# Ordering of the weight-quarter buffers among Pool, Vector, Scalar and the sync queue in the paired projection, and the schedule of the modulation-weight loads

A Trainium2 kernel in raw Bass, reviewed for correctness before it was run.

## The reference

~~~python
import math
import jax
import jax.numpy as jnp
from jax import lax
import numpy as np
D_MODEL = 1024
BATCH = 1
SEQ = 128
DEPTH = 2
DEC_BATCH = 1
DEC_SEQ = 512
PAST_LEN = 128
GRID_W = 64
D_A = D_MODEL
FOURIER_GROUPS = 4
FOURIER_GROUP_DIM = D_A // FOURIER_GROUPS
D_B = D_MODEL
CONV_K = 3
FC_IN = 2 * D_A + 4 * D_B
SSD_EXPAND = 2
SSD_D_INNER = SSD_EXPAND * D_MODEL
SSD_HEAD_DIM = 64
SSD_HEADS = SSD_D_INNER // SSD_HEAD_DIM
SSD_GROUPS = 8
SSD_D_STATE = 128
SSD_CONV_DIM = SSD_D_INNER + 2 * SSD_GROUPS * SSD_D_STATE
SSD_IN = SSD_D_INNER + SSD_CONV_DIM + 2 * SSD_HEADS
CHUNK = 128
EPS = 1e-6
kernel_name = "hybrid_fourier_shortconv_ssd_diffusion_step"
def rmsnorm(x, g):
    xf = x.astype(jnp.float32)
    y = xf * lax.rsqrt(jnp.mean(xf * xf, axis=-1, keepdims=True) + EPS)
    return (y * g.astype(jnp.float32)).astype(x.dtype)
def dwconv3(u, w, rows, row_len):
    bsz, L, C = u.shape
    ug = u.reshape(bsz, rows, row_len, C)
    up = jnp.pad(ug, ((0, 0), (0, 0), (1, 1), (0, 0)))
    y = up[:, :, :-2] * w[0] + up[:, :, 1:-1] * w[1] + up[:, :, 2:] * w[2]
    return y.reshape(bsz, L, C)
def fc_mixer(h, w_in, conv_w, w_out, rows, row_len):
    bsz, L, _ = h.shape
    proj = h @ w_in
    u_a, z_a, b_b, c_b, v_b, z_b = jnp.split(proj, 6, axis=-1)
    ua = u_a.astype(jnp.float32).reshape(bsz, L, FOURIER_GROUPS, FOURIER_GROUP_DIM)
    y_a = jnp.fft.fftn(ua, axes=(1, 3), norm="ortho").real.reshape(bsz, L, D_A).astype(h.dtype)
    y_a = y_a * jax.nn.silu(z_a)
    y_b = b_b * dwconv3(c_b * v_b, conv_w, rows, row_len)
    y_b = y_b * jax.nn.silu(z_b)
    return jnp.concatenate([y_a, y_b], axis=-1) @ w_out
def ssd_scan(x, dt, a, b_in, c_in, h0):
    bsz, L, H, P = x.shape
    G, N = b_in.shape[2], b_in.shape[3]
    R = H // G
    nc = L // CHUNK
    xd = (x * dt[..., None]).reshape(bsz, nc, CHUNK, G, R, P)
    la_cum = jnp.cumsum((dt * a).reshape(bsz, nc, CHUNK, G, R), axis=2)
    bc = b_in.reshape(bsz, nc, CHUNK, G, N)
    cc = c_in.reshape(bsz, nc, CHUNK, G, N)
    causal = jnp.tril(jnp.ones((CHUNK, CHUNK), dtype=bool))[None, None, :, :, None, None]
    seg = la_cum[:, :, :, None] - la_cum[:, :, None, :]
    decay = jnp.exp(jnp.where(causal, seg, -jnp.inf))
    cb = jnp.einsum('bclgn,bcsgn->bclsg', cc, bc)
    y_diag = jnp.einsum('bclsgr,bcsgrp->bclgrp', decay * cb[..., None], xd)
    decay_to_end = jnp.exp(la_cum[:, :, -1:] - la_cum)
    st = jnp.einsum('bclgn,bclgr,bclgrp->bcgrpn', bc, decay_to_end, xd)
    chunk_decay = jnp.exp(la_cum[:, :, -1])
    def step(hc, inp):
        st_c, dec_c = inp
        return hc * dec_c[..., None, None] + st_c, hc
    h_final, h_in = lax.scan(step, h0.reshape(bsz, G, R, P, N),
                             (jnp.swapaxes(st, 0, 1), jnp.swapaxes(chunk_decay, 0, 1)))
    h_in = jnp.swapaxes(h_in, 0, 1)
    y_off = jnp.einsum('bclgn,bcgrpn,bclgr->bclgrp', cc, h_in, jnp.exp(la_cum))
    y = (y_diag + y_off).reshape(bsz, L, H, P)
    return y, h_final.reshape(bsz, H, P, N)
def ssd_mixer(h, w_in, conv_w, conv_b, dt_bias, a_log, d_skip, norm_g, w_out, h0_f, h0_b):
    bsz, L, _ = h.shape
    proj = h @ w_in
    z = proj[..., :SSD_D_INNER]
    xbc = proj[..., SSD_D_INNER:SSD_D_INNER + SSD_CONV_DIM]
    dt_raw = proj[..., SSD_D_INNER + SSD_CONV_DIM:]
    xbc = jax.nn.silu(dwconv3(xbc, conv_w, 1, L) + conv_b).astype(jnp.float32)
    xs = xbc[..., :SSD_D_INNER].reshape(bsz, L, SSD_HEADS, SSD_HEAD_DIM)
    bs = xbc[..., SSD_D_INNER:SSD_D_INNER + SSD_GROUPS * SSD_D_STATE].reshape(bsz, L, SSD_GROUPS, SSD_D_STATE)
    cs = xbc[..., SSD_D_INNER + SSD_GROUPS * SSD_D_STATE:].reshape(bsz, L, SSD_GROUPS, SSD_D_STATE)
    dt = jax.nn.softplus(dt_raw.astype(jnp.float32).reshape(bsz, L, 2, SSD_HEADS)
                         + dt_bias.astype(jnp.float32))
    a = -jnp.exp(a_log.astype(jnp.float32))
    y_f, hf = ssd_scan(xs, dt[:, :, 0], a[0], bs, cs, h0_f.astype(jnp.float32))
    flip = lambda t: jnp.flip(t, axis=1)
    y_b, hb = ssd_scan(flip(xs), flip(dt[:, :, 1]), a[1], flip(bs), flip(cs), h0_b.astype(jnp.float32))
    y = y_f + flip(y_b) + d_skip.astype(jnp.float32)[:, None] * xs
    y = y.reshape(bsz, L, SSD_D_INNER) * jax.nn.silu(z.astype(jnp.float32))
    yg = y.reshape(bsz, L, SSD_GROUPS, SSD_D_INNER // SSD_GROUPS)
    yg = yg * lax.rsqrt(jnp.mean(yg * yg, axis=-1, keepdims=True) + EPS)
    y = yg.reshape(bsz, L, SSD_D_INNER) * norm_g.astype(jnp.float32)
    return y.astype(h.dtype) @ w_out, hf.astype(h.dtype), hb.astype(h.dtype)
def trunk(x, cond, rows, row_len, h0, w_mod, b_mod, norm_g, fc_w_in, fc_conv_w, fc_w_out,
          ssd_w_in, ssd_conv_w, ssd_conv_b, ssd_dt_bias, ssd_a_log, ssd_d, ssd_norm_g,
          ssd_w_out, final_norm_g):
    cond_act = jax.nn.silu(cond)
    states = []
    for layer in range(DEPTH):
        shift, scale, gate = jnp.split(cond_act @ w_mod[layer] + b_mod[layer], 3, axis=-1)
        hm = rmsnorm(x, norm_g[layer]) * (1 + scale[:, None]) + shift[:, None]
        i = layer // 2
        if layer % 2 == 0:
            out = fc_mixer(hm, fc_w_in[i], fc_conv_w[i], fc_w_out[i], rows, row_len)
        else:
            out, hf, hb = ssd_mixer(hm, ssd_w_in[i], ssd_conv_w[i], ssd_conv_b[i], ssd_dt_bias[i],
                                    ssd_a_log[i], ssd_d[i], ssd_norm_g[i], ssd_w_out[i],
                                    h0[:, i, 0], h0[:, i, 1])
            states.append(jnp.stack([hf, hb], axis=1))
        x = x + gate[:, None] * out
    return rmsnorm(x, final_norm_g), jnp.stack(states, axis=1)
def setup_inputs(seed: int = 0) -> dict:
    key = jax.random.key(seed)
    ks = jax.random.split(key, 24)
    nrm = lambda k, shape, s: jax.random.normal(k, shape, jnp.float32) * s
    ne = (DEPTH + 1) // 2
    no = DEPTH // 2
    dt0 = jnp.exp(jax.random.uniform(ks[14], (no, 2, SSD_HEADS), jnp.float32,
                                     minval=math.log(1e-3), maxval=math.log(1e-1)))
    return {
        "x_prompt": nrm(ks[0], (BATCH, SEQ, D_MODEL), 1.0),
        "x_sample": nrm(ks[1], (DEC_BATCH, DEC_SEQ, D_MODEL), 1.0),
        "state_ssm": nrm(ks[2], (DEC_BATCH, no, 2, SSD_HEADS, SSD_HEAD_DIM, SSD_D_STATE), 0.3),
        "c": nrm(ks[3], (DEC_BATCH, D_MODEL), 1.0),
        "c_ctx": nrm(ks[4], (D_MODEL,), 1.0),
        "w_mod": nrm(ks[5], (DEPTH, D_MODEL, 3 * D_MODEL), D_MODEL ** -0.5),
        "b_mod": nrm(ks[6], (DEPTH, 3 * D_MODEL), 0.02),
        "norm_g": 1.0 + nrm(ks[7], (DEPTH, D_MODEL), 0.02),
        "fc_w_in": nrm(ks[8], (ne, D_MODEL, FC_IN), D_MODEL ** -0.5),
        "fc_conv_w": nrm(ks[9], (ne, CONV_K, D_B), CONV_K ** -0.5),
        "fc_w_out": nrm(ks[10], (ne, D_A + D_B, D_MODEL), (D_A + D_B) ** -0.5),
        "ssd_w_in": nrm(ks[11], (no, D_MODEL, SSD_IN), D_MODEL ** -0.5),
        "ssd_conv_w": nrm(ks[12], (no, CONV_K, SSD_CONV_DIM), CONV_K ** -0.5),
        "ssd_conv_b": nrm(ks[13], (no, SSD_CONV_DIM), 0.02),
        "ssd_dt_bias": dt0 + jnp.log(-jnp.expm1(-dt0)),
        "ssd_a_log": jnp.log(jax.random.uniform(ks[15], (no, 2, SSD_HEADS), jnp.float32, minval=1.0, maxval=16.0)),
        "ssd_d": 1.0 + nrm(ks[16], (no, SSD_HEADS), 0.1),
        "ssd_norm_g": 1.0 + nrm(ks[17], (no, SSD_D_INNER), 0.02),
        "ssd_w_out": nrm(ks[18], (no, SSD_D_INNER, D_MODEL), SSD_D_INNER ** -0.5),
        "final_norm_g": 1.0 + nrm(ks[19], (D_MODEL,), 0.02),
    }
def reference(x_prompt, x_sample, state_ssm, c, c_ctx, w_mod, b_mod, norm_g, fc_w_in, fc_conv_w,
              fc_w_out, ssd_w_in, ssd_conv_w, ssd_conv_b, ssd_dt_bias, ssd_a_log, ssd_d,
              ssd_norm_g, ssd_w_out, final_norm_g):
    params = (w_mod, b_mod, norm_g, fc_w_in, fc_conv_w, fc_w_out, ssd_w_in, ssd_conv_w,
              ssd_conv_b, ssd_dt_bias, ssd_a_log, ssd_d, ssd_norm_g, ssd_w_out, final_norm_g)
    h0_ctx = jnp.zeros((x_prompt.shape[0],) + state_ssm.shape[1:], x_prompt.dtype)
    y_prompt, new_state_ssm = trunk(x_prompt, c_ctx[None, :], 1, x_prompt.shape[1], h0_ctx, *params)
    rows = x_sample.shape[1] // GRID_W
    y_sample, _ = trunk(x_sample, c, rows, GRID_W, state_ssm, *params)
    return (y_prompt, y_sample, new_state_ssm)
_drawn_inputs = setup_inputs
def setup_inputs(seed=0):
    import zlib
    import numpy as np
    out = dict(_drawn_inputs(seed))
    spreads = {}
    factors = {'ssd_d': 4.353, 'ssd_norm_g': 6.856, 'final_norm_g': 2.801}
    for name, (base, spread) in spreads.items():
        noise = np.random.default_rng([zlib.crc32(name.encode()), seed]).standard_normal(out[name].shape)
        drawn = base * np.exp(spread * noise) if base else spread * noise
        out[name] = jnp.asarray(drawn.astype(out[name].dtype))
    for name, factor in factors.items():
        out[name] = (out[name] * factor).astype(out[name].dtype)
    return out
~~~

## The kernel before

This version passed the check below.

Parts that the change does not touch are left out, as marked.

~~~python
from contextlib import ExitStack
import concourse.bass as bass
from concourse import mybir
F32 = mybir.dt.float32
F32R = mybir.dt.float32r
ALU = mybir.AluOpType
ACT = mybir.ActivationFunctionType
P = 128
D = 1024
KT = D // P
LAT, CTX = 512, 128
TOK = LAT + CTX
NT = TOK // P
SEGS = ((0, LAT), (LAT, TOK))
HALF = TOK // 2
FC_IN = 6 * D
UNIT = 1024
RING = 4
EPS = 1e-6
N_PLAIN = 4
PAIRS = range(2, 24)
PARTS = 7
N_OUT = 16
OUT0 = 160
IN1 = OUT0 + N_OUT
G = 8
UPG = 6
OUT1 = IN1 + G * UPG
UNITS = OUT1 + N_OUT
SKIPPED = OUT0 // 4 - 1
HEADS = 32
DI = 2048
SSD_IN = 6208
# ... lines 34 to 41 left out
def build_step(nc, A, outs):
    y_prompt, y_sample, new_state = outs
    mod_scr = nc.dram_tensor("mod_scr", (4, 2, D), F32, kind="Internal").ap()
    x1_scr = nc.dram_tensor("x1_scr", (P, NT * D), F32, kind="Internal").ap()
    l_scr = nc.dram_tensor("l_scr", (64, TOK), F32, kind="Internal").ap()
    y_scr = nc.dram_tensor("y_scr", (P, 16, TOK), F32, kind="Internal").ap()
# ... lines 48 to 52 left out
    with ctx:
        def sb(name, shape, dt=F32):
            return ctx.enter_context(nc.sbuf_tensor(name, shape, dt))
        def sem(name):
            return ctx.enter_context(nc.semaphore(name))
        PS = ctx.enter_context(nc.psum_tensor("PS", [P, 8, 512], F32))
# ... lines 59 to 80 left out
        with nc.sbuf_tensor("under", [P, 20480], F32), nc.sbuf_tensor("s_ops", [P, 5120], F32R) as s_ops:
            pass
        NBIG = 26500
# ... lines 84 to 110 left out
        HG = 129
# ... lines 112 to 179 left out
        GTW = 206
        GT = take(G, GTW)
        CPG = take(G, 16)
# ... lines 183 to 229 left out
        half_landed = [sem(f"half_landed{k}") for k in range(2)]
        w_sums = sem("w_sums")
        s_done, s_hi = sem("s_done"), sem("s_hi")
        modw_landed = [sem(f"modw_landed{t}") for t in range(2)]
# ... lines 234 to 334 left out
        RING_STEPS = (list(range(8)) + list(range(16, 24)), list(range(8, 16)) + list(range(24, 32)))
        SPLITS = (list(range(24)), RING_STEPS[1])
        SPLIT_BASE = (0, len(SPLITS[0]))
        TAIL = (range(8, 16), range(0, 8))
# ... lines 339 to 409 left out
        OUT_TILES = {2: 22, 4: 23, 9: 24, 10: 25, 11: 26, 12: 27, 13: 28, 14: 29, 15: 30, 16: 31}
# ... lines 411 to 494 left out
        TPAIR = (2, 4, 2, 4, 6)
# ... lines 496 to 688 left out
            return ("u", "za")[n % 2] if n < 8 else ("c", "v", "b", "zb")[(n - 8) % 4]
        def turn(n):
            return n // 2 if n < 8 else (n - 8) // 4
        def pair_cols(n):
            block = {"u": 0, "za": D, "c": 3 * D, "v": 4 * D, "b": 2 * D, "zb": 5 * D}[kind(n)]
            return tuple(block + P * (2 * turn(n) + j) for j in range(2))
        PAIR_COLS = {n: pair_cols(n) for n in PAIRS}
        H0, H1 = slice(0, HALF), slice(HALF, TOK)
        B11, T2, B21, T3, T1, T4, B22 = range(PARTS)
        BANK = (0, 1, 2, 3, 0, 1, 2)
        U2, C11, U3, C22, TS, C21, C12 = range(1, 8)
        def sums(n, k):
            return 7 * (n - 2) + k
        def token_part(r, kt):
            if r == B11:
                return h_hi[:, kt, H0], h_lo[:, kt, H0]
            if r == B21:
                return h_hi[:, 4 + kt, H0], h_lo[:, 4 + kt, H0]
            if r == T4:
                return h_hi[:, 4 + kt, H1], h_lo[:, 4 + kt, H1]
            hi, lo = {T2: S2, T3: S3, T1: S1, B22: S4}[r]
            return hi[:, kt, :], lo[:, kt, :]
        def part_pe(pe, n, r):
            pe.wait_ge(lo_ready, pair_base(n) + r + 1)
            for kt in range(4):
                ws = slice(kt * P, (kt + 1) * P)
                hh, hl = token_part(r, kt)
                for j, (w, h) in enumerate(((qhi[r], hh), (qhi[r], hl), (qlo[r], hh))):
                    mm = pe.matmul(PS[:, BANK[r], 0:HALF], w[:, ws], h, start=(kt == 0 and j == 0), stop=(kt == 3 and j == 2))
            mm.then_inc(unit_used, 3 if (n, r) == (23, B22) else 1)
        def pair_pe(pe, n):
            if n == 7:
                mod_reduce_pe(pe, 0, 4)
            if n == 15:
                mod_reduce_pe(pe, 1, 4)
            if n == 2:
                pe.wait_ge(act_freed, 4)
            else:
                pe.wait_ge(combined, sums(n - 1, TS))
            part_pe(pe, n, B11)
            if n == 2:
                pe.wait_ge(s_done, 5)
            else:
                pe.wait_ge(combined, sums(n - 1, C21))
            part_pe(pe, n, T2)
            if n > 2:
                pe.wait_ge(combined, sums(n - 1, C12))
            part_pe(pe, n, B21)
            if n == 2:
                pe.wait_ge(s_done, 6)
            part_pe(pe, n, T3)
            if n == 2:
                pe.wait_ge(s_done, 7)
            pe.wait_ge(p1_copied, n - 1)
            part_pe(pe, n, T1)
            pe.wait_ge(combined, sums(n, U2))
            part_pe(pe, n, T4)
            pe.wait_ge(combined, sums(n, C11))
            if n == 2:
                pe.wait_ge(s_done, 8)
            part_pe(pe, n, B22)
        def quarter_wait(eng, n, q):
            eng.wait_ge(half_landed[q % 2], 32 * (n - 1))
        def part_hi(act, n, r):
            if n == 2:
                act.wait_ge(unit_used, r // 2 + 1)
            else:
                act.wait_ge(unit_used, pair_base(n - 1) + r + 1)
            if r in (B11, B21, B22):
                quarter_wait(act, n, {B11: 0, B21: 1, B22: 3}[r])
            else:
                act.wait_ge(w_sums, 4 * (n - 2) + {T1: 1, T2: 2, T4: 3, T3: 4}[r])
            act.activation(qhi[r], b22_raw[n % 2] if r == B22 else qraw[r], ACT.Copy).then_inc(hi_ready, 3 if (n, r) == (23, B22) else 1)
        def part_lo(dve, n, r):
            dve.wait_ge(hi_ready, pair_base(n) + r + 1)
            if r in (B11, B21, B22, T1, T2):
                dve.wait_ge(w_sums, 4 * (n - 2) + {B11: 1, T1: 2, B21: 3, T2: 3, B22: 4}[r])
            dve.tensor_tensor(qlo[r], b22_raw[n % 2] if r == B22 else qraw[r], qhi[r].bitcast(F32), ALU.subtract).then_inc(
                lo_ready, 3 if (n, r) == (23, B22) else 1)
        def weights_pool(pool, n):
            quarter_wait(pool, n, 0)
            if n == 2:
                pool.wait_ge(lo_ready, 3)
            else:
                pool.wait_ge(lo_ready, pair_base(n - 1) + T1 + 1)
            pool.tensor_tensor(qraw[T1], qraw[T3], qraw[B11], ALU.subtract).then_inc(w_sums, 1)
            quarter_wait(pool, n, 1)
            pool.wait_ge(w_sums, 4 * n - 7)
            pool.tensor_tensor(qraw[T2], b22_raw[n % 2], qraw[T1], ALU.subtract).then_inc(w_sums, 1)
            if n > 2:
                pool.wait_ge(lo_ready, pair_base(n - 1) + T4 + 1)
            pool.wait_ge(w_sums, 4 * n - 6)
            pool.tensor_tensor(qraw[T4], qraw[T2], qraw[B21], ALU.subtract).then_inc(w_sums, 1)
            pool.tensor_tensor(qraw[T3], b22_raw[n % 2], qraw[T3], ALU.subtract).then_inc(w_sums, 1)
        def pair_dst(n):
            return {"u": ut, "za": sz_a, "c": cv_c, "v": cv, "b": cv_c, "zb": sz_b}[kind(n)]
        def fourier_first_pe(pe):
            pe.wait_ge(lo_ready, 4)
            pe.wait_ge(act_freed, 2)
            channel_tile(pe, 3, 1)
            dft_pe(pe, 0)
        def dft_pe(pe, i):
            pe.wait_ge(ub_ready, 2 * i + 2)
            if i == 0:
                pe.wait_ge(act_freed, 3)
                pe.wait_ge(dft_landed, 32)
            else:
                pe.wait_ge(ya_done, 2 * i)
            if i == 3:
                pe.wait_ge(row_copied, 1)
            for b, src in enumerate((2, 3, 0, 1, None)):
                if b == 4:
                    pe.wait_ge(ab_act, 4 * i + 1)
                for kt in range(2):
                    lhs = ut[:, kt, LAT:TOK] if src is None else ub[:, kt, src * P:(src + 1) * P]
                    mm = pe.matmul(PS[:, 4 + b % 4, 0:2 * HG], lhs, dft_g[:, kt, :], start=(kt == 0), stop=(kt == 1))
                mm.then_inc(gd_ready, 1)
            pe.wait_ge(ab_dve, i + 1)
            for kt in range(2):
                for r in (0, 1, 3, 2, 4):
                    if kt == 0 and r in (0, 2, 4):
                        pe.wait_ge(ab_act, 4 * i + r // 2 + 2)
                    o = PS[:, (5, 7)[kt], r * P:(r + 1) * P] if r < 4 else PS[:, (6, 4)[kt], 0:P]
                    v = (0, 3, 2, 1, 4)[r] if kt else r
                    pe.matmul(o, ab[:, v, 2 * kt, :], dft_l[:, r if r < 4 else 12, :], start=True, stop=False)
                    mm = pe.matmul(o, ab[:, v, 2 * kt + 1, :], dft_l[:, (4 + 4 * kt + r) if r < 4 else 13 + kt, :], start=False, stop=True)
                mm.then_inc(ld_ready, 1)
        def s_hi_act(act, k):
            hi = (S2, S3, S1, S4)[k][0]
            raw = (S2raw, S3raw, S1raw, S4raw)[k]
            act.wait_ge(s_done, (3, 2, 1, 4)[k])
            if k == 3:
                act.wait_ge(unit_used, 4)
            act.activation(hi, raw, ACT.Copy).then_inc(s_hi, 1)
        def s_lo_dve(dve, k):
            hi, lo = (S2, S3, S1, S4)[k]
            raw = (S2raw, S3raw, S1raw, S4raw)[k]
            dve.wait_ge(s_hi, k + 1)
            if k == 3:
                dve.wait_ge(unit_used, 4)
            dve.tensor_tensor(lo, raw, hi.bitcast(F32), ALU.subtract).then_inc(s_done, 1)
        def fourier_first_act(act):
            for k in range(4):
                act.wait_ge(unit_used, k + 1)
                src = pair_view(2 if k == 2 else k % 2)
                if k < 2:
                    act.activation(halves(ut[:, k, :]), src, ACT.Copy).then_inc(act_freed, 1)
                else:
                    act.activation(halves(sz_a[:, k - 2, :]), src, ACT.Silu).then_inc(act_freed, 1)
                if k == 1:
                    s_hi_act(act, 0)
                if k == 2:
                    s_hi_act(act, 1)
                    s_hi_act(act, 2)
                    part_hi(act, 2, B11)
                    part_hi(act, 2, T2)
            dft_act(act, 0)
            s_hi_act(act, 3)
            part_hi(act, 2, B21)
            part_hi(act, 2, T3)
            part_hi(act, 2, T1)
            part_hi(act, 2, T4)
            part_hi(act, 2, B22)
        def dft_act(act, i):
            act.wait_ge(gd_ready, 5 * i + 1)
# ... lines 854 to 863 left out
        def pair_act(act, n):
            k = kind(n)
            dst = pair_dst(n)
            act.wait_ge(unit_used, pair_base(n) + B11 + 1)
            if n > 2:
                act.wait_ge(combined, sums(n - 1, C11))
            act.activation(s1, PS[:, BANK[B11], 0:HALF], ACT.Copy).then_inc(p1_copied, 1)
            if n < 23:
                part_hi(act, n + 1, B11)
            if k == "b":
                tap_center(act, turn(n), 0)
# ... lines 875 to 879 left out
            if n < 23:
                part_hi(act, n + 1, T2)
                part_hi(act, n + 1, B21)
                part_hi(act, n + 1, T3)
                part_hi(act, n + 1, T1)
            else:
                y_split_act(act, 0, 0)
# ... lines 887 to 892 left out
            if n < 23:
                part_hi(act, n + 1, T4)
                part_hi(act, n + 1, B22)
            else:
                split_hi(act, OUT0 + 2, 2)
# ... lines 898 to 939 left out
        def fourier_first_dve(dve):
# ... lines 941 to 953 left out
            s_lo_dve(dve, 1)
            part_lo(dve, 2, B11)
            part_lo(dve, 2, T2)
            s_lo_dve(dve, 2)
            ab_dve_ops(dve, 0)
            s_lo_dve(dve, 3)
            part_lo(dve, 2, B21)
            part_lo(dve, 2, T3)
            part_lo(dve, 2, T1)
            part_lo(dve, 2, T4)
            part_lo(dve, 2, B22)
            ya_dve(dve, 0)
        ctaps = [0]
# ... lines 967 to 989 left out
        MOD_TILE = {2: 0, 3: 2, 5: 5, 7: 8, 8: 11, 9: 12, 11: 13, 12: 14, 13: 15, 15: 16, 16: 17, 17: 18, 19: 19, 20: 20, 21: 21}
        def pair_dve(dve, n):
# ... lines 992 to 995 left out
            if n < 23:
                part_lo(dve, n + 1, B11)
            dve.wait_ge(unit_used, base + T2 + 1)
            dve.wait_ge(p1_copied, n - 1)
            if n > 2:
                dve.wait_ge(combined, sums(n - 1, C12))
            dve.tensor_tensor(u2, PS[:, BANK[T2], 0:HALF], s1, ALU.add).then_inc(combined, 1)
            if k == "b":
                tap_left(dve, i, 0)
            dve.wait_ge(unit_used, base + B21 + 1)
            if k == "za":
                dve.wait_ge(ya_done, 2 * i)
# ... lines 1008 to 1010 left out
            if k == "zb":
                dve.wait_ge(yb_done, 2 * i)
            dve.tensor_tensor(dst[:, 0, H0], PS[:, BANK[B21], 0:HALF], s1, ALU.add).then_inc(combined, 1)
            if k == "b":
                tap_right(dve, i, 0)
# ... lines 1016 to 1020 left out
            if n < 23:
                part_lo(dve, n + 1, T2)
            else:
                y_split_dve(dve, 0, 0)
            dve.wait_ge(unit_used, base + T1 + 1)
            dve.wait_ge(combined, sums(n, U3))
            dve.tensor_tensor(dst[:, 1, H1], PS[:, BANK[T1], 0:HALF], u3, ALU.add).then_inc(combined, 1)
            dve.tensor_tensor(u2, PS[:, BANK[T1], 0:HALF], u2, ALU.add).then_inc(combined, 1)
            if n < 23:
                part_lo(dve, n + 1, B21)
            else:
                split_lo(dve, OUT0, 0)
# ... lines 1033 to 1045 left out
            if n < 23:
                part_lo(dve, n + 1, T3)
                part_lo(dve, n + 1, T1)
            else:
                y_split_dve(dve, 0, 1)
                split_lo(dve, OUT0 + 1, 1)
            dve.wait_ge(unit_used, base + B22 + 1)
            dve.wait_ge(combined, sums(n, TS))
            dve.tensor_tensor(dst[:, 1, H0], PS[:, BANK[B22], 0:HALF], u2, ALU.add).then_inc(combined, 1)
            if k == "u":
                dve.wait_ge(combined, sums(n, C12))
                fold_dve(dve, 1)
            if k == "v":
                dve.wait_ge(combined, sums(n, C12))
                dve.tensor_tensor(cv[:, 1, :], cv[:, 1, :], cv_c[:, 1, :], ALU.mult).then_inc(conv_mult, 1)
            if k == "b":
                tap_right(dve, i, 1)
                dve.wait_ge(combined, sums(n, C12))
                dve.wait_ge(conv_step, ctaps[0])
                dve.tensor_tensor(cc[:, 1, :], cv_c[:, 1, :], cc[:, 1, :], ALU.mult).then_inc(conv_mult, 2)
            if k == "za":
                ab_dve_ops(dve, i)
            if n < 23:
                part_lo(dve, n + 1, T4)
                part_lo(dve, n + 1, B22)
            else:
                split_lo(dve, OUT0 + 2, 2)
            if n == 2:
                mod_tile_dve(dve, 1)
            if k == "za":
                mod_tile_dve(dve, MOD_TILE[n] + 1)
                mod_tile_dve(dve, MOD_TILE[n] + 2)
            if n == 23:
                split_lo(dve, OUT0 + 3, 3)
            if n in MOD_TILE and k in ("v", "c"):
                mod_tile_dve(dve, MOD_TILE[n])
        def mod_tile_dve(dve, m):
            c, k = m // 8, m % 8
            dve.wait_ge(acc_step, 2 * m)
            dve.wait_ge(modw_landed[m % 2], 16 * (m // 2 + 1))
            if k == 0:
                dve.wait_ge(bias_landed, 16 * c + 16)
                if c:
                    dve.wait_ge(red_ready, c)
            for s in range(2):
                dve.scalar_tensor_tensor(out=acc[:, s, :], in0=mod_w[:, m % 2, :], scalar=cond[:, s, k:k + 1],
                                         in1=bias_rows if k == 0 else acc[:, s, :], op0=ALU.mult, op1=ALU.add).then_inc(acc_step, 1)
        def mod_reduce_pe(pe, c, bank):
            pe.wait_ge(acc_step, 16 * c + 16)
            if c == 0:
                pe.wait_ge(ya_done, 6)
            for s in range(2):
                for b in range(2):
                    q = 32 * (2 * s + b)
                    mm = pe.matmul(PS[q:q + 32, bank, :], ones[:, 0:32], acc[:, s, 512 * b:512 * b + 512], start=True, stop=True)
            mm.then_inc(red_ready, 1)
        def mod_row_act(act, c):
            act.wait_ge(red_ready, c + 1)
            if c:
                act.wait_ge(row_stored, 16 * c)
            act.activation(mod_row, PS[:, (4, 4, 5, 4)[c], :], ACT.Copy).then_inc(row_copied, 1)
        def bias_load(pool, c):
            if c:
                pool.wait_ge(acc_step, 16 * c - 14)
            b_flat = A["b_mod"].rearrange("a n -> (a n)").rearrange("(o n) -> o n", o=1)
            pool.dma_start(bias_rows[0:1, :], b_flat[:, 2048 + 1024 * c:3072 + 1024 * c]).then_inc(bias_landed, 16)
        def row_store(pool, c):
            pool.wait_ge(row_copied, c + 1)
            pool.dma_start(mod_scr[c].rearrange("c (b n) -> (c b) n", n=512), mod_row[0:P:32, :]).then_inc(row_stored, 16)
        def mod_load(pool, m):
            if m < 2:
                pool.wait_ge(s_done, 8)
            else:
                pool.wait_ge(acc_step, 2 * m - 2)
            c, k = m // 8, m % 8
            src = wm_src[0][:, k, 2048:3072] if c == 0 else wm_src[1][:, k, 1024 * (c - 1):1024 * c]
            pool.dma_start(mod_w[:, m % 2, :], src).then_inc(modw_landed[m % 2], 16)
        def yb_pool(pool, i):
            for j in range(2):
                pool.wait_ge(conv_mult, 6 * i + (4, 6)[j])
                pool.wait_ge(gates_done, 6 + 2 * i + j + 1)
                pool.tensor_tensor(yT[:, 8 + 2 * i + j, :], cc[:, j, :], sz_b[:, j, :], ALU.mult).then_inc(yb_done, 1)
        MOD_LOADS = {2: (2, 3), 3: (4,), 4: (5, 6), 5: (7,), 6: (8, 9), 7: (10,), 8: (11, 12), 9: (13,), 10: (14,), 12: (15,), 13: (16,),
                     14: (17,), 16: (18,), 17: (19,), 18: (20,), 20: (21,), 21: (22,), 22: (23,)}
        def pair_pool(pool):
            weights_pool(pool, 2)
            pool.wait_ge(s_done, 8)
            pool.memset(bias_rows, 0.0).then_inc(pool_set, 1)
            pool.wait_ge(pool_set, 4)
            bias_load(pool, 0)
            mod_load(pool, 0)
            mod_load(pool, 1)
            for n in PAIRS:
                if n < 23:
                    weights_pool(pool, n + 1)
                if n in (12, 16, 20):
                    yb_pool(pool, (n - 12) // 4)
                for m in MOD_LOADS.get(n, ()):
                    mod_load(pool, m)
                if n == 4:
                    bias_load(pool, 1)
                if n == 8:
                    row_store(pool, 0)
                if n == 9:
                    bias_load(pool, 2)
                if n == 16:
                    row_store(pool, 1)
                if n == 17:
                    bias_load(pool, 3)
            yb_pool(pool, 3)
            for m in range(24, 32):
                mod_load(pool, m)
                if m == 25:
                    row_store(pool, 2)
        def ssd_unit_src(g, k):
            if k < 4:
                col = (DI + 256 * g, DI + 256 * g + P, 2 * DI + P * g, 2 * DI + D + P * g)[k]
                return ssd_src[:, :, bass.ds(col, P)]
            return ssd_src[:, 4 * (k - 4):4 * (k - 4) + 4].rearrange("p k (g n) -> p k g n", n=64)[:, :, bass.ds(4 * g, 4)]
        def ssd_load(sp, g, k, slot):
            dst = raw_w[:, slot, :].rearrange("p (k n) -> p k n", n=P)
            if k >= 4:
                dst = raw_w[:, slot, :].rearrange("p (k g n) -> p k g n", k=4, n=64)
            sp.dma_start(dst, ssd_unit_src(g, k)).then_inc(landed[slot], 16)
        def state_view(t, d, g):
            return t[0, 0, d].rearrange("(g j q) p n -> (q p) g j n", j=2, q=2)[:, bass.ds(g, 1), :, :]
        def lfb_load(sp, g, c, slot):
            src = l_scr.rearrange("(g r) t -> g r t", r=8)[bass.ds(g, 1), :, c * P:(c + 1) * P]
            sp.dma_start(lfb[:, slot, :, :], src.partition_broadcast(P)).then_inc(lfb_landed[slot], 16)
        def table(tab, off, n):
            return tab[:, 0:200].rearrange("p (c k) -> p c k", c=NT)[:, :, off:off + n]
        def all_tables(off, n):
            return GT[:, :, 0:200].rearrange("p g (c k) -> p c g k", c=NT)[:, :, :, off:off + n]
        EL, DTO, WDT, DEC, DLT, NLB = 0, 8, 16, 24, 32, 36
        def perm(v):
            return v.rearrange("p (d g h) -> p g d h", d=2, g=G)
        def by_group(v):
            return v.rearrange("p c (g r) -> p c g r", g=G)
        def table_sp(sp):
            sp.dma_start(dtw_raw, ssd_src[:, :, SSD_IN - 64:SSD_IN]).then_inc(dtw_landed, 16)
        def params_sp(sp):
            sp.wait_ge(acc_step, 64)
            sp.dma_start(b_in, A["ssd_dt_bias"][0].rearrange("d h -> (d h)").partition_broadcast(P)).then_inc(bc_landed, 16)
            sp.dma_start(a_in, A["ssd_a_log"][0].rearrange("d h -> (d h)").partition_broadcast(P)).then_inc(bc_landed, 16)
            sp.dma_start(d_in, A["ssd_d"][0].partition_broadcast(P)).then_inc(bc_landed, 16)
        wd = [y[:, :, :].rearrange("p a b -> p (a b)")[:, 0:512].rearrange("p (k g r) -> p k g r", k=KT, g=G) for y in (y_hi, y_lo)]
        def dt_weights_act(act):
            act.wait_ge(unit_used, OUT0 + 12)
            act.wait_ge(dtw_landed, 16)
            src = dtw_raw.rearrange("p k (d g h) -> p k d g h", d=2, g=G)
            for d in range(2):
                act.activation(wd[0][:, :, :, 4 * d:4 * d + 4], src[:, :, d], ACT.Copy).then_inc(dtw_hi, 1)
        def dt_weights_dve(dve):
            dve.wait_ge(unit_used, OUT0 + 12)
            for d in range(2):
                dve.wait_ge(dtw_hi, d + 1)
                dve.tensor_tensor(wd[1][:, :, :, 4 * d:4 * d + 4], dtw_raw.rearrange("p k (d g h) -> p k d g h", d=2, g=G)[:, :, d],
                                  wd[0][:, :, :, 4 * d:4 * d + 4].bitcast(F32), ALU.subtract).then_inc(dtw_lo, 1)
# ... lines 1204 to 1361 left out
        TAP_RANGES = {0: ((0, 0, HALF - 1), (0, HALF - 1, HALF), (1, HALF, LAT - 1), (1, LAT, TOK - 1)),
                      2: ((0, 1, HALF), (1, HALF, HALF + 1), (1, HALF + 1, LAT), (1, LAT + 1, TOK))}
        BODY = {
            "PE": """
                P00 CB0 P01 T0 P02 T1 T2 P03 T3 T4 P04 P05 P06 CB1 H0 S0 P07 P10 P11 P12 P13 P14 P15 P16 P17 S1 P20 S2 P21 P22 SC0
                P23 P24 Y0 Y1 P25 P26 P27 P30 P31 P32 P33 P34 P35 YT0 P36 P37 Y2 Z00 Z01 YT1 Z10 Y3 Z11 Z20 Z21 YT2 Z30 Y4 Z31 Z40
                YT3 Z41 YT4
# ... lines 1369 to 1386 left out
        LAST = {
            "PE": """
                T0 T1 T2 T3 T4 H0 CB0 CB1 S0 S1 S2 O0 SC0 Y0 O1 O2 Y1 YT0 O3 Y2 O4 YT1 O5 Y3 YT2 O6 Y4 O7 YT3 YT4
                """.split(),
            "ACT": """
# ... lines 1392 to 1405 left out
        PROLOGUE = """
# ... lines 1407 to 1747 left out
                        pool.wait_ge(dx_done, g + 1)
                    xd = pool.tensor_tensor(hv(uu[:, r, :]), xh(k), heads(dx[:, k, :]), ALU.mult)
                    if k == 4:
                        xd.then_inc(u_done, 1)
                    else:
                        ch.tick(xd)
                        ch.tick(pool.tensor_tensor(yo[:, 0:256], yo[:, 0:256], yo[:, 256:512], ALU.add))
                        ch.sync()
                        pool.tensor_tensor(uu[:, r, :], uu[:, r, :], yo[:, 0:256], ALU.add).then_inc(u_done, 1)
                elif ev == "rs":
                    pool.wait_ge(sqy_done, b0 + k + 1)
                    pool.tensor_tensor(ry[:, r:r + 1], ssy[:, r:r + 1], eps_col[:, :], ALU.add).then_inc(msy_done, 1)
                    pool.wait_ge(msy_done, b0 + k + 1)
                    pool.tensor_tensor(ry[:, r:r + 1], ry[:, r:r + 1], half_neg[:, :], ALU.pow).then_inc(ry_done, 1)
                elif ev == "grp":
                    more = (not B.static) or g + 2 < G
                    if not B.static or g + 1 < G:
                        pool.wait_ge(yt_done, b0 + 1)
                        pool.wait_ge(conv_done, 4 * g + 4)
                        groups_copy(pool, g + 1, g + 2 if more else None, 1 - B.par, B.par).then_inc(grp_done, 1)
        def ssd_sp(sp, B):
            g, n = B.g, B.n
            b0 = 5 * g
            for ev, a in B.steps("SP"):
                k = a[0]
                if ev == "ey":
                    early_sp(sp, k)
                    continue
                if ev == "dt":
                    dt_sp(sp, k)
                    continue
                if ev == "ld":
                    u, slot = B.unit(k)
                    sp.wait_ge(lo_ready, u + 3)
                    if B.static and n + 1 >= G:
                        out_load(sp, 1, k)
                    else:
                        ssd_load(sp, 2 * B.i + (B.par + 2), k, (slot + 6) % RING)
                elif ev == "lfb":
                    if B.static and g == G - 1 and k >= 3:
                        continue
                    sp.wait_ge(m_done, b0 + k + 1)
                    gg, c = (g, k + 2) if k < 3 else (g + 1, k - 3)
                    lfb_load(sp, gg, c, B.count2(k)[1])
                elif ev == "nst":
                    sp.wait_ge(sc_done, g + 1)
                    for d in range(2):
                        sp.dma_start(state_view(new_state, d, g)[:, 0], nst.rearrange("p (j n) -> p j n", j=4)[:, 2 * d:2 * d + 2, :]).then_inc(small_stored, 16)
                    if not (B.static and g + 1 == G):
                        sp.wait_ge(h_T, g + 1)
                        for d in range(2):
                            sp.dma_start(h0r[:, 2 * d:2 * d + 2, :], state_view(A["state_ssm"], d, g + 1)[:, 0]).then_inc(h0_landed, 16)
                elif ev == "yst":
                    _, r = B.count2(k)
                    sp.wait_ge(yt_done, b0 + k + 2)
                    sp.dma_start(y_scr[:, bass.ds(2 * g, 2), k * P:(k + 1) * P], ysb[:, r, :, :]).then_inc(y_stored[r], 16)
        def all_groups(eng, part):
            part(eng, Body(-1, 1, ssd=False))
            with eng.Fori(0, 3) as i:
                part(eng, Body(i, 0))
                part(eng, Body(i, 1))
            part(eng, Body(3, 0))
            part(eng, Body(3, 1, proj=False))
        PAR_DMAS = 6
        def quarter_loads(sp, n):
            pair = PAIR_COLS[n]
            for q, (slot, kt0, col) in enumerate(((0, 0, pair[0]), (2, 4, pair[0]), (3, 0, pair[1]), (6, 4, pair[1]))):
                if n == 2:
                    sp.wait_ge(lo_ready, slot // 2 + 1)
                elif q < 3:
                    sp.wait_ge(lo_ready, pair_base(n - 1) + slot + 1)
                elif n == 3:
                    sp.wait_ge(lo_ready, 4)
                else:
                    sp.wait_ge(lo_ready, pair_base(n - 2) + slot + 1)
                sp.dma_start((b22_raw[n % 2] if q == 3 else qraw[slot]).rearrange("p (k n) -> p k n", n=P),
                             fc_src[:, kt0:kt0 + 4, col:col + P]).then_inc(half_landed[q % 2], 16)
        def out_load(sp, layer, v):
            u = (OUT0, OUT1)[layer] + v
            w = (v + (4 if layer and v >= 8 else 0)) % 8
            sp.dma_start(raw_w[:, u % 4, :].rearrange("p (k n) -> p k n", k=2),
                         wout_src[layer][:, 2 * w:2 * w + 2, 512 * (v // 8):512 * (v // 8) + 512]).then_inc(landed[u % 4], 16)
        @block.sync
        def _(sp):
            xs = A["x_sample"][0].rearrange("(t p) d -> p t d", p=P)
            for t in range(NT):
                sp.dma_start(x[:, t, :], xs[:, t, :] if t < 4 else A["x_prompt"][0]).then_inc(x_landed[t], 16)
            sp.dma_start(praw[0:96, 0, :], A["ssd_conv_w"].rearrange("a k (t n) -> (a k t) n", n=P)).then_inc(par_landed, 16)
            sp.dma_start(praw[96:128, 0, :], A["ssd_conv_b"].rearrange("a (t n) -> (a t) n", n=P)).then_inc(par_landed, 16)
            sp.dma_start(praw[0:16, 1, :], A["norm_g"].rearrange("a (t n) -> (a t) n", n=P)).then_inc(par_landed, 16)
            sp.dma_start(praw[16:40, 1, :], A["fc_conv_w"].rearrange("a k (t n) -> (a k t) n", n=P)).then_inc(par_landed, 16)
            sp.dma_start(praw[40:56, 1, :], A["ssd_norm_g"].rearrange("a (t n) -> (a t) n", n=P)).then_inc(par_landed, 16)
            sp.dma_start(praw[56:72, 1, :], A["b_mod"].rearrange("a (t n) -> (a t) n", n=P)[0:16, :]).then_inc(par_landed, 16)
            def chunk_load(c):
                for t in range(KT):
                    if c == 1 and t % 4 == 0:
                        sp.wait_ge(wm_used, t // 4 + 1)
                    src = wm_src[0][:, t, 0:2 * D].rearrange("p (s n) -> p s n", s=2)[:, :, 512 * c:512 * c + 512]
                    sp.dma_start(wm[:, t], src).then_inc(wm_landed[2 * c + t // 4], 16)
            def first_load(u):
                col = (0, P, D, D + P)[u]
                sp.dma_start(raw_w[:, u, :], fc_src[:, :, col:col + P]).then_inc(landed[u], 16)
            chunk_load(0)
            first_load(0)
            first_load(1)
            first_load(2)
            chunk_load(1)
            first_load(3)
            sp.wait_ge(wm_used, 4)
            sp.dma_start(dft_g, A["dft_group"]).then_inc(dft_landed, 16)
            sp.dma_start(dft_l, A["dft_token"]).then_inc(dft_landed, 16)
            for n in PAIRS:
                quarter_loads(sp, n)
            for v in range(8):
                sp.wait_ge(lo_ready, pair_base(23) + 2 * v + 2 if v < 3 else OUT0 + v - 3)
                out_load(sp, 0, v)
            sp.wait_ge(unit_used, OUT0)
            sp.wait_ge(row_stored, 16)
            for c in range(2):
                sp.dma_start(gate0[:, c, :], mod_scr[0, c].partition_broadcast(P)).then_inc(gate_landed, 16)
            sp.wait_ge(yb_done, 8)
            sp.dma_start(x[:, 0:4, :], xs).then_inc(x_back, 16)
            sp.dma_start(x[:, 4, :], A["x_prompt"][0]).then_inc(x_back, 16)
            for v in range(8, N_OUT):
                sp.wait_ge(lo_ready, OUT0 + v - 3)
                out_load(sp, 0, v)
                if v == 11:
                    sp.wait_ge(row_stored, 48)
                    sp.dma_start(praw3[0:32, :], mod_scr[1:3].rearrange("k c (j n) -> (k c j) n", n=P)).then_inc(p3_landed, 16)
            table_sp(sp)
            params_sp(sp)
            for k in range(4):
                sp.wait_ge(lo_ready, IN1 + k - 3)
                ssd_load(sp, 0, k, k)
            sp.wait_ge(x_updated, 10)
            sp.dma_start(x1_scr[:, 0:4 * D], x[:, 0:4, :].rearrange("p t d -> p (t d)")).then_inc(y_stored[0], 16)
            sp.dma_start(x1_scr[:, 4 * D:5 * D], x[:, 4, :]).then_inc(y_stored[1], 16)
            for k in range(4, 6):
                sp.wait_ge(lo_ready, IN1 + k - 3)
                ssd_load(sp, 0, k, k % RING)
            all_groups(sp, ssd_sp)
            sp.wait_ge(y_ready, 5 * G)
            sp.wait_ge(u_done, 5 * G)
            for r in range(2):
                sp.wait_ge(y_stored[r], 16 + 16 * (18 - r))
            sp.dma_start(yT[:, 12:14, :], y_scr[:, 12:14, :]).then_inc(y_back[6], 16)
            sp.wait_ge(yt_done, 1 + 5 * G)
            sp.wait_ge(y_stored[0], 16 + 16 * 20)
            sp.wait_ge(y_stored[1], 16 + 16 * 20)
            sp.dma_start(yT[:, 14:16, :], y_scr[:, 14:16, :]).then_inc(y_back[7], 16)
            for v in range(8, N_OUT):
# ... lines 1899 to 2042 left out
_INS = ["x_prompt", "x_sample", "state_ssm", "c", "c_ctx", "w_mod", "b_mod", "norm_g", "fc_w_in", "fc_conv_w", "fc_w_out",
        "ssd_w_in", "ssd_conv_w", "ssd_conv_b", "ssd_dt_bias", "ssd_a_log", "ssd_d", "ssd_norm_g", "ssd_w_out", "final_norm_g"]
_OUTS = [(1, CTX, D), (1, LAT, D), (1, 1, 2, HEADS, 64, P)]
def kernel(**inputs):
# ... lines 2047 to 2053 left out
    for name, a in given.items():
        arrays[f"in_{name}_dram"] = a
        args[name] = nc.dram_tensor(f"in_{name}_dram", a.shape, mybir.dt.from_np(a.dtype), kind="ExternalInput").ap()
    outs = [nc.dram_tensor(f"out_{i}_dram", shape, F32, kind="ExternalOutput").ap() for i, shape in enumerate(_OUTS)]
# ... lines 2058 to 2061 left out
~~~

## The change

The change takes the Pool engine's weight sums off the Vector engine's path: `part_lo` no longer waits on `w_sums` before computing a low part. The protection of the raw quarters moves to `quarter_loads`, where the sync engine waits for the Pool sums that read a quarter before it loads the next pair over it. Modulation load 3 moves one pair later, so that Pool forms pair 4's weight sums before it blocks on `acc_step`.

~~~diff
--- before.py
+++ after.py
@@ -760,10 +760,8 @@
                 act.wait_ge(w_sums, 4 * (n - 2) + {T1: 1, T2: 2, T4: 3, T3: 4}[r])
             act.activation(qhi[r], b22_raw[n % 2] if r == B22 else qraw[r], ACT.Copy).then_inc(hi_ready, 3 if (n, r) == (23, B22) else 1)
         def part_lo(dve, n, r):
             dve.wait_ge(hi_ready, pair_base(n) + r + 1)
-            if r in (B11, B21, B22, T1, T2):
-                dve.wait_ge(w_sums, 4 * (n - 2) + {B11: 1, T1: 2, B21: 3, T2: 3, B22: 4}[r])
             dve.tensor_tensor(qlo[r], b22_raw[n % 2] if r == B22 else qraw[r], qhi[r].bitcast(F32), ALU.subtract).then_inc(
                 lo_ready, 3 if (n, r) == (23, B22) else 1)
         def weights_pool(pool, n):
             quarter_wait(pool, n, 0)
@@ -1124,9 +1122,9 @@
             for j in range(2):
                 pool.wait_ge(conv_mult, 6 * i + (4, 6)[j])
                 pool.wait_ge(gates_done, 6 + 2 * i + j + 1)
                 pool.tensor_tensor(yT[:, 8 + 2 * i + j, :], cc[:, j, :], sz_b[:, j, :], ALU.mult).then_inc(yb_done, 1)
-        MOD_LOADS = {2: (2, 3), 3: (4,), 4: (5, 6), 5: (7,), 6: (8, 9), 7: (10,), 8: (11, 12), 9: (13,), 10: (14,), 12: (15,), 13: (16,),
+        MOD_LOADS = {2: (2,), 3: (3, 4), 4: (5, 6), 5: (7,), 6: (8, 9), 7: (10,), 8: (11, 12), 9: (13,), 10: (14,), 12: (15,), 13: (16,),
                      14: (17,), 16: (18,), 17: (19,), 18: (20,), 20: (21,), 21: (22,), 22: (23,)}
         def pair_pool(pool):
             weights_pool(pool, 2)
             pool.wait_ge(s_done, 8)
@@ -1819,8 +1817,10 @@
                 elif n == 3:
                     sp.wait_ge(lo_ready, 4)
                 else:
                     sp.wait_ge(lo_ready, pair_base(n - 2) + slot + 1)
+                if q != 2 and n > (3 if q == 3 else 2):
+                    sp.wait_ge(w_sums, 4 * (n - 4) + 4 if q == 3 else 4 * (n - 3) + (1, 3)[q])
                 sp.dma_start((b22_raw[n % 2] if q == 3 else qraw[slot]).rearrange("p (k n) -> p k n", n=P),
                              fc_src[:, kt0:kt0 + 4, col:col + P]).then_inc(half_landed[q % 2], 16)
         def out_load(sp, layer, v):
             u = (OUT0, OUT1)[layer] + v
~~~

## The check

The check is the build for the chip, then a run in the instruction-level simulator with its race detector on. The run must end, and the outputs must be finite and agree with the reference within bounds. The ways it can end:

A. it passes
B. a data race: two accesses to the same memory (SBUF, PSUM or DRAM) that nothing orders, a PSUM bank conflict among them
C. a semaphore race: a wait that different increments can meet, or an increment or clear that is not ordered with a wait and can change what the wait sees
D. deadlock or hang: instructions wait on each other for ever, whether the build finds the cycle, the simulator stops, or the run times out
E. NaN or inf turns up in an output or on the way
F. wrong values: finite, but they differ from the reference by more than the check allows
G. a read of memory that was never written or still holds another tile's data, or an access out of bounds
H. the build refuses the kernel: no space, an operand or instruction that the hardware rules do not allow, or a check of the builder such as low-precision accumulation
I. the chip stops the program with an error

## The review, before the run

**Layout.** The waits `slot // 2 + 1` (pair 2) and `pair_base(23) + 2 * v + 2` (output loads) show that `qraw[r]` is half of `raw_w` slot `r // 2`. So `raw_w[:, 0]` holds B11 and T2, slot 1 holds B21 and T3, slot 2 holds T1 and T4, and slot 3 holds the B22 buffers.

Pool reads raw parts in four sums per pair:
- +1: T1 = T3 − B11
- +2: T2 = B22 − T1
- +3: T4 = T2 − B21
- +4: T3 = B22 − T3

**Quarter reloads.**
- q0 over B11: the old reader is sum +1 of pair n−1, value 4(n−3)+1. The new wait matches.
- q1 over B21: the reader is sum +3, value 4(n−3)+3. It matches.
- q2 over T3: `part_hi` of T3 waits for +4, and the load waits for T3's `lo_ready`. Safe without a new wait.
- q3 over `b22_raw[n % 2]`: the previous user is pair n−2, and 4(n−4)+4 is its last sum. It matches. For n = 3 the buffer has its first use by a pair, so no earlier sum reads it.

**Pool's own reuse.**
- T1: rewriting it follows the wait `4 * n - 6` of the pair before, so sum +2's read is finished.
- T2: rewriting it follows `4 * n - 7` of the new pair, which covers the previous pair's +3.
- The Scalar and Vector reads of T1, T2 and T4 are covered by the `lo_ready` waits in `weights_pool`.

**half_landed counts.** Each semaphore gets 32 per pair. The next pair's first increment follows a `lo_ready` that needed the full count. Unchanged.

**Deadlock.** The old Vector waits already implied every new SP wait, so no cycle is added there. For the moved load, `weights_pool(4)` needs low parts of pair 3, and these are computed in `pair_dve(2)`. Tile 3 is consumed at the end of pair 3. Loads still issue in order 2, 3, 4, so `modw_landed` counts are unchanged.

**Least trusted place: the end of the pairs.** `lo_ready` also frees these buffers for the output projection. The first output load waits only for `pair_base(23) + 2 * v + 2`, which for v = 0 is `pair_base(23) + 2`: the low parts of B11 and T2. `out_load(sp, 0, 0)` has u = 160, slot 0, and overwrites all 1024 columns, T2 included.

Before the change, `part_lo` for T2 waited on `4 * (n - 2) + 3`. At n = 23 that is 87, the sum `qraw[T4] = qraw[T2] - qraw[B21]` that reads T2. Now `part_lo` waits only on `hi_ready`. The Scalar copy behind that waited on `w_sums` ≥ 86, which is T2's production. Nothing in this chain reaches 87.

The other SP waits do not help. `quarter_loads(23)` waits for at most 83, from pair 22. Pool's later signals (`yb_done`, the modulation loads) that precede this point on Vector come from earlier pairs. So Pool's read of T2 for pair 23 and SP's DMA write into the same bytes are unordered.

The read would usually finish long before the write, so values would probably be right. A detector that follows required semaphore values should still report the pair. It would miss it only if a wait inherited everything already signalled when it was passed.

**Other output loads.** v = 1 requires T3's low part. Its high part waited for 88, so all four sums are covered from there on. v = 2 and v = 3 come later still.

**Remaining areas.** Shapes, dtypes, PSUM banks and arithmetic are untouched. No new memory is read before it is written. SP's new waits are on a monotone semaphore that only Pool raises.

Chances: A 0.21, B 0.70, C 0.03, D 0.03, E 0.005, F 0.01, G 0.005, H 0.005, I 0.005.

Forecast: B

## The result

The version failed with a data race.

~~~text
RaceCondition: Single-core race (core 0)
WRITE(raw_w) without proper synchronization with prior op READ(raw_w) which is Pool instruction #145, but this WRITE is only synchronized with Pool instructions through #144. The current op is SDMA packets on HWDGE queue of SP (qSPDynamicHW) engines 0,1,2,3,4,5,6,7,8,9,10,11,12,13,14,15 (#121 on engine 0).
Prior Instruction I-12749 :  PL TensorTensor wait:S[w_sums]>=86 out=[dt.float32@raw_w_set+2560:[[4096, 128], [1, 512]]] in=[dt.float32@raw_w_set+512:[[4096, 128], [1, 512]], dt.float32@raw_w_set+1024:[[4096, 128], [1, 512]]] op=AluOpType.subtract  update:S[w_sums]++1
Current Instruction I-327 :  SP DMACopy wait:S[lo_ready]>=153 out=[dt.float32@raw_w_set:[[4096, 128], [512, 2], [1, 512]]] in=[dt.float32@in_fc_w_out_dram_set:[[1024, 128], [131072, 2], [1, 512]]] queue=qSPDynamicHW mode=Copy oob_is_err=True cce_op=AluOpType.bypass single_packet=False ant_dge_precooked=True  update:S[landed0]+=16
~~~

## The repair

A later version passed the same check. Against the failing version:

~~~diff
--- before.py
+++ after.py
@@ -1852,18 +1852,19 @@
             first_load(1)
             first_load(2)
             chunk_load(1)
             first_load(3)
             sp.wait_ge(wm_used, 4)
             sp.dma_start(dft_g, A["dft_group"]).then_inc(dft_landed, 16)
             sp.dma_start(dft_l, A["dft_token"]).then_inc(dft_landed, 16)
             for n in PAIRS:
                 quarter_loads(sp, n)
+            sp.wait_ge(w_sums, 4 * len(PAIRS))
             for v in range(8):
                 sp.wait_ge(lo_ready, pair_base(23) + 2 * v + 2 if v < 3 else OUT0 + v - 3)
                 out_load(sp, 0, v)
             sp.wait_ge(unit_used, OUT0)
             sp.wait_ge(row_stored, 16)
             for c in range(2):
                 sp.dma_start(gate0[:, c, :], mod_scr[0, c].partition_broadcast(P)).then_inc(gate_landed, 16)
             sp.wait_ge(yb_done, 8)
             sp.dma_start(x[:, 0:4, :], xs).then_inc(x_back, 16)
~~~

## Why

**The operations.** The reported write is the DMA with `wait:S[lo_ready]>=153`. It fills `raw_w_set` from offset 0 with two runs of 512 columns, which is all 1024 columns of slot 0. Its source is `in_fc_w_out_dram_set`, so it is an output-projection load. In the `v` loop, `pair_base(23) + 2 * v + 2` with v = 0 gives `pair_base(23) + 2`. The printed 153 then puts `pair_base(23)` at 151.

The reported read is the Pool subtract with `wait:S[w_sums]>=86`. It reads offsets +512 and +1024 and writes +2560. With 512 columns per part these are parts 1, 2 and 5, which `range(PARTS)` names T2, B21 and T4. The instruction is `qraw[T4] = qraw[T2] - qraw[B21]`, and its wait `4 * n - 6` equals 86 only for n = 23. Its increment takes `w_sums` to 87. The bytes in dispute are T2, columns 512 to 1023 of slot 0.

**The chain that remains.** Value 153 of `lo_ready` means that the low parts of B11 and T2 of pair 23 are done. The low part of T2 follows its high part through `hi_ready`. The high part waited in `part_hi` for `4 * (n - 2) + 2`, which is 86, the sum that makes T2. The next Pool instruction reads T2 and signals 87. No wait on the way to the DMA asks for 87.

**What removed the order.** The deleted lines in `part_lo` held the low part of T2 back until `w_sums` reached `4 * (n - 2) + 3`, which is 87 at n = 23. So `lo_ready` at 153 used to imply that Pool had finished reading T2. The change put replacement waits into `quarter_loads` only. Those guard the next pair's loads over B11 and B21, and the load over the same B22 buffer two pairs later. Pair 23 has no next pair, and the user that follows it over `raw_w` is `out_load`, which got no replacement. `quarter_loads` for pair 23 itself asks for at most 4 · 20 + 3 = 83.

The message agrees: the write is "only synchronized with Pool instructions through #144", and the read is #145.

**The repair.** `sp.wait_ge(w_sums, 4 * len(PAIRS))` stands after the pair loads and before the `v` loop. `PAIRS` has 22 members, so the value is 88, the last sum of pair 23. Sync now issues no output load until Pool has finished every read of the raw quarters. This is a real ordering between reader and writer, so it cures the race, and the repaired version passed the check. A wait for 87 before v = 0 would also order this pair of accesses (not run). From v = 1 on, 155 requires the low part of T3, whose high part already waited for 88.

The repair leaves the waits in `quarter_loads` and the moved modulation load alone. Since the version with both passes, neither causes the fault.

**Not settled.** The tool reports missing order, so the run does not show whether on a chip the DMA would land before Pool read T2, nor what the outputs would have been. It does not say which instruction is #144.

## On a chip

Yes, it could do harm on a chip: the DMA could overwrite T2 while Pool still reads it, which would corrupt the T4 weights of pair 23 and so could give wrong values. The Trainium skill's page "Trainium Architecture — The Big Picture" calls unsynchronised concurrent access to one memory a real hazard, and the code puts no wait between the two. Nothing shown says how often the write would win, since it must first follow a Scalar copy and a Vector subtract.

## The review in hindsight

The review chose the right letter and named the very pair of accesses that the tool reported. The deciding step was to follow `lo_ready` past the pair loop to its next user: "`lo_ready` also frees these buffers for the output projection." It then put numbers on both sides: 87 was needed for Pool's read of T2, while the chain gave only 86, "T2's production".

It also compared the deleted wait with what the output load still waited for, instead of only checking that the new waits in `quarter_loads` were right, which they were. Its layout, inferred from `slot // 2 + 1` and the output-load wait, is confirmed for T2, B21 and T4 by the offsets +512, +1024 and +2560 in the message; the message does not show where the B22 buffers lie. It left open whether the detector would let a wait inherit everything already signalled; the "through #144" wording shows that here it did not cover the read.

## What to carry to other kernels

When a wait is deleted from an engine whose own semaphore others use as a "buffer free" signal, list every waiter on that semaphore and recompute what its value still implies about third-party readers. Replacement waits placed on the loop's own reloads do not cover a reuse after the loop, so check the last trips against whatever code reuses the buffer there. For each such hand-over, write down the value that the last reader signals and the largest value that the chain requires. If the chain falls short even by one, as 86 against 87 did here, the two accesses race unless something else orders them.
